# Transformer block with two attention kinds and routed mixture of experts

A Trainium2 kernel in Tile, and a series of changes to it. Each change is traced through the code, then its result is given.

The kernel normalises 512 rows of x, projects them to queries, keys and values, runs differential and stick-breaking attention, adds the output projection to x, routes each row to two of 32 experts and adds their outputs. Float32 operands are split into a high and a low F32R part, so TensorE forms each projection as three products accumulated in PSUM. A `Weave` object interleaves matmul bundles with later steps: `wv.chain` makes a function due a number of ticks after the step that queued it. PSUM tags have two banks each, SBUF pools are stacked on the left and right sides and later pools reuse released bytes, and expert weights stream through a ring of slots. Tile derives every semaphore from the accesses to tiles and keeps a tile's slot until its last accessor is done.

## The inputs

The reference program's inputs, by name, type and shape:

~~~text
x: float32 [1, 512, 1024]
g_attn: float32 [1, 1024]
w_in: float32 [1, 1024, 3072]
qn_g: float32 [1, 64]
kn_g: float32 [1, 64]
lam_q1: float32 [1, 64]
lam_k1: float32 [1, 64]
lam_q2: float32 [1, 64]
lam_k2: float32 [1, 64]
subln_g: float32 [1, 128]
sb_out_g: float32 [1, 64]
rel_bias: float32 [32, 4]
w_o: float32 [1, 1024, 1024]
g_ffn: float32 [1, 1024]
w_router_g: float32 [1, 1024, 4]
b_router_g: float32 [1, 4]
w_router_e: float32 [1, 1024, 32]
b_router_e: float32 [1, 32]
w1: float32 [1, 32, 1024, 512]
w3: float32 [1, 32, 1024, 512]
w2: float32 [1, 32, 512, 1024]
~~~

## The kernel

This version passes the check below. Parts that the changes do not touch are left out, as marked.

~~~python
from contextlib import ExitStack
import numpy as np
import concourse.bass as bass
import concourse.tile as tile
from concourse import mybir
from concourse._compat import with_exitstack
F32 = mybir.dt.float32
F32R = mybir.dt.float32r
BF16 = mybir.dt.bfloat16
I32 = mybir.dt.int32
U32 = mybir.dt.uint32
AF = mybir.ActivationFunctionType
ALU = mybir.AluOpType
AX = mybir.AxisListType
PSUM = bass.MemoryType.PSUM
DRAM = bass.MemoryType.DRAM
P = 128
SEQ = 512
D = 1024
NT = SEQ // P
KC = D // P
NE = 32
HID = 512
SLOTS = 64
EPS = 1e-6
BIG = 1e30
class Weave:
    def __init__(self):
        self.gens, self.due, self.tick = [], [], 0
    def add(self, gen):
        self.gens.append(gen)
    def later(self, n, fn):
        self.due.append((self.tick + n, fn))
    def chain(self, *stages):
        n = 0
        for d, fn in stages:
            n += d
            self.later(n, fn)
# ... lines 39 to 51 left out
    def fill(self, n):
        for _ in range(n):
            self.step()
    def flush(self):
        while self.due:
            now, self.due = sorted(self.due, key=lambda d: d[0]), []
            for _, fn in now:
                fn()
@with_exitstack
def tile_block(ctx: ExitStack, tc: tile.TileContext, a: dict, out: bass.AP):
    nc = tc.nc
    const = ctx.enter_context(tc.tile_pool(name="const", bufs=1, side="left"))
    dram = ctx.enter_context(tc.tile_pool(name="dram", bufs=1, space=DRAM))
    psum = ctx.enter_context(tc.tile_pool(name="psum", bufs=2, space=PSUM))
    def bank(tag, shape=(P, 512), name=None):
        return psum.tile(list(shape), F32, tag=tag, name=name or f"ps_{tag}")
    pool_w8 = tc.alloc_tile_pool(name="w8", bufs=1, side="left", reuse_waits="tile")
    pool_q8 = tc.alloc_tile_pool(name="q8", bufs=1, side="left", reuse_waits="tile")
    pool_raw = tc.alloc_tile_pool(name="raw", bufs=1, side="left", reuse_waits="tile")
    pool_at = tc.alloc_tile_pool(name="at", bufs=1, side="left", reuse_waits="tile")
    pool_mx = tc.alloc_tile_pool(name="mx", bufs=1, side="right", reuse_waits="tile")
    mixh = pool_mx.tile([P, NT, KC, P], F32R, name="mixh")
    mixl = pool_mx.tile([P, NT, KC, P], F32R, name="mixl")
    pool_mx.seal()
    pool_ht = tc.alloc_tile_pool(name="ht", bufs=1, side="right", reuse_waits="tile")
# ... lines 77 to 81 left out
    def quad(tag, dt=F32R):
        return pool_q8.tile([P, 2, 2, SEQ], dt, tag=tag, name=tag, bufs=2)
# ... lines 84 to 91 left out
    COLS = {}
# ... lines 93 to 96 left out
    ORDER = [(g, n, j) for g in ("da", "sb") for j in range(2) for n in ("q", "k", "v")]
    N_IN = len(ORDER)
    KF = 6
    PIECES = [(i, w_in[:, k:k + 2, COLS[c]:COLS[c] + 256], k // 2) for i, c in enumerate(ORDER)
# ... lines 101 to 104 left out
    def load_w():
        if len(raw) < len(PIECES):
            i, src, n = PIECES[len(raw)]
            raw[i, n] = pool_raw.tile([P, 2, 256], F32, tag="w_raw", name="w_raw", bufs=4)
            nc.sync.dma_start(raw[i, n], src)
    def split_pieces(i, eng):
        wh = pool_w8.tile([P, 2048], F32R, tag="w_h", name="w_h", bufs=2)
        wl = pool_w8.tile([P, 2048], F32R, tag="w_l", name="w_l", bufs=2)
        if i == N_IN + 4:
            wh, wl = (w.rearrange("p (k c) -> p k c", k=2) for w in (wh, wl))
            part = lambda w, n: w[:, :, 256 * n:256 * n + 256]
        else:
            wh, wl = (w.rearrange("p (k c) -> p k c", c=256) for w in (wh, wl))
            part = lambda w, n: w[:, 2 * n:2 * n + 2]
        split[i] = (wh, wl)
        def high(n):
            nc.scalar.copy(part(wh, n), raw[i, n])
        def low(n):
            eng.tensor_tensor(part(wl, n), raw[i, n], part(wh, n).bitcast(F32), op=ALU.subtract)
            load_w()
        return [lambda f=f, n=n: f(n) for j, _, n in PIECES if j == i for f in (high, low)]
    nc.sync.dma_start(x_t[0], x_in[0])
    ga = a["g_attn"]
    nc.scalar.dma_start(g_all, bass.AP(tensor=ga.tensor, offset=ga.offset, ap=[[0, P], [1, D]]))
    gqk = const.tile([P, 2], F32, name="gqk")
    gsub = const.tile([P, 1], F32, name="gsub")
    gsb = const.tile([P, 1], F32, name="gsb")
    col = lambda ap, n: bass.AP(tensor=ap.tensor, offset=ap.offset, ap=[[1, n], [1, 1]])
    load_w()
    load_w()
    nc.sync.dma_start(x_t[1], x_in[1])
    load_w()
    load_w()
    for t in range(2, NT):
        nc.sync.dma_start(x_t[t], x_in[t])
    for m in range(2):
        rows = slice(64 * m, 64 * m + 64)
        nc.sync.dma_start(gqk[rows, 0:1], col(a["qn_g"], 64))
        nc.sync.dma_start(gqk[rows, 1:2], col(a["kn_g"], 64))
    ident = const.tile([P, P], F32, name="ident")
    ones_f = const.tile([P, P], F32, name="ones_f")
    nc.vector.memset(ones_f, 1.0)
    nc.gpsimd.affine_select(ident, ones_f, pattern=[[1, P]], compare_op=ALU.is_equal, fill=0.0,
                            base=0, channel_multiplier=-1)
    neg_half = const.tile([P, 8], F32, name="neg_half")
    nc.gpsimd.memset(neg_half, -0.5)
    def rstd_of(dst, ss, n, w):
        nc.vector.tensor_scalar(ss, ss, 1.0 / n, EPS, op0=ALU.mult, op1=ALU.add)
        nc.gpsimd.tensor_tensor(dst, ss, neg_half[:, :w], op=ALU.pow)
    hTh = pool_ht.tile([P, NT, KC, P], F32R, name="hTh")
    hTl = pool_ht.tile([P, NT, KC, P], F32R, name="hTl")
    sqs = [quad("kh", F32).rearrange("p a b c -> p a (b c)") for _ in range(2)]
    sqs = [sqs[t // 2][:, t % 2] for t in range(NT)]
    rs0 = const.tile([P, NT], F32, name="rs0")
    def square(t):
        ss = const.tile([P, 1], F32, tag="ss1", name="ss1", bufs=2)
        nc.scalar.activation(sqs[t], x_t[t], AF.Square, accum_out=ss)
        rstd_of(rs0[:, t:t + 1], ss, D, 1)
    def scale(t):
        for h in range(2):
            cs = slice(h * 512, h * 512 + 512)
            nc.vector.scalar_tensor_tensor(sqs[t][:, cs], x_t[t][:, cs], rs0[:, t:t + 1], g_all[:, cs],
                                           op0=ALU.mult, op1=ALU.mult)
    def turn_x(t, *between):
        for h in range(2):
            pb = bank("tr")
            for k in range(4):
                c = (4 * h + k) * P
                nc.tensor.transpose(pb[:, k * P:(k + 1) * P], sqs[t][:, c:c + P], ident)
            ph = pb.rearrange("p (k t) -> p k t", k=4)
            dh = hTh[:, t, 4 * h:4 * h + 4]
            nc.scalar.copy(dh, ph)
            for f in between[h:h + 1]:
                f()
            nc.vector.tensor_tensor(hTl[:, t, 4 * h:4 * h + 4], ph, dh.bitcast(F32),
                                    op=ALU.subtract)
    first = split_pieces(0, nc.gpsimd)
    high, low = first[0::2], first[1::2]
    square(0)
    high[0](), high[1](), low[0]()
    scale(0)
    square(1)
    low[1]()
    turn_x(0, high[2], high[3])
    low[2](), low[3]()
    scale(1)
    square(2)
    lamv = pool_at.tile([P, 4, 64], F32, name="lamv")
    rb = pool_at.tile([32, 4], F32, name="rb")
    bt = pool_q8.tile([P, 4, 512], F32, tag="bt", name="bt")
    vdram = dram.tile([4, P, 640], F32, name="vdram")
    def small_loads():
        nc.sync.dma_start(rb, a["rel_bias"])
        nc.sync.dma_start(oh_rel, a["rel_onehot"])
        for m in range(2):
            nc.sync.dma_start(gsb[64 * m:64 * m + 64], col(a["sb_out_g"], 64))
        nc.sync.dma_start(gsub, col(a["subln_g"], 128))
        for i, n in enumerate(("lam_q1", "lam_k1", "lam_q2", "lam_k2")):
            s = a[n]
            nc.sync.dma_start(lamv[:, i], bass.AP(tensor=s.tensor, offset=s.offset, ap=[[0, P], [1, 64]]))
    def bias_rows():
        nc.vector.tensor_scalar(gsub, gsub, 0.8, None, op0=ALU.mult)
        for c0, c1 in ((0, 512), (512, 640)):
            pb = bank("o")
            nc.tensor.matmul(pb[:4, :c1 - c0], lhsT=rb, rhs=oh_rel[:, c0:c1], start=True, stop=True)
            nc.scalar.mul(vneg[:, c0:c1], pb[:4, :c1 - c0], -1.0)
        nc.sync.dma_start(vdram, vneg.unsqueeze(1).to_broadcast([4, P, 640]))
    def with_split(i, bundles, at=(5, 6, 7, 8, 9, 10, 11, 12)):
        todo = None
        for n, b in enumerate(bundles):
            if n == at[0]:
                todo = split_pieces(i + 1, nc.vector)
            if n in at and todo:
                todo.pop(0)()
            yield b
        for f in todo or []:
            f()
    def rows_bundles(lh, ll, w, t0, pb, order, first_k=True, last_k=True):
        wh, wl = w
        for u in range(2):
            for n, k in enumerate(order):
                st, sp = first_k and n + u == 0, last_k and n == len(order) - 1 and u == 1
                for x, y, first, last in ((ll, wh, st, False), (lh, wl, False, False), (lh, wh, False, sp)):
                    nc.tensor.matmul(pb[:, u], lhsT=x[:, t0 + u, k], rhs=y[:, k], start=first, stop=last,
                                     skip_group_check=True)
                if n % 2 == 1:
                    yield
    def cols_bundles(w, c, pb):
        wh, wl = w
        cs = slice(c * P, (c + 1) * P)
        for k in range(KC):
            nc.tensor.matmul(pb, lhsT=wl[:, k, cs], rhs=hTh[:, :, k], start=(k == 0), stop=False)
            nc.tensor.matmul(pb, lhsT=wh[:, k, cs], rhs=hTl[:, :, k], start=False, stop=False)
            nc.tensor.matmul(pb, lhsT=wh[:, k, cs], rhs=hTh[:, :, k], start=False, stop=(k == KC - 1))
            if k == KC - 1:
                return
            yield
    def halves(e):
        return slice(64 * e, 64 * e + 64), slice(64 - 64 * e, 128 - 64 * e)
    def put_q(qs, src, gain=None):
        g = [1.0 if gain is None else gain[halves(e)[0]] for e in range(2)]
        for e in range(2):
            hi, lo = halves(e)
            nc.scalar.activation(qs(hi, e), src(hi), AF.Copy, scale=g[e])
        def low():
            for e in range(2):
                hi, lo = halves(e)
                nc.vector.scalar_tensor_tensor(qs(lo, e), src(hi), g[e], qs(hi, e).bitcast(F32), op0=ALU.mult,
                                               op1=ALU.subtract)
        wv.chain((1, low))
    def put_k(kh, kl, src, gain=None):
        g = [1.0 if gain is None else gain[halves(e)[0]] for e in range(2)]
        for e in range(2):
            hi, lo = halves(e)
            nc.scalar.activation(kh(hi, e), src(hi), AF.Copy, scale=g[e])
        def low():
            for e in range(2):
                hi, lo = halves(e)
                nc.vector.scalar_tensor_tensor(kl(hi, e), src(hi), g[e], kh(hi, e).bitcast(F32), op0=ALU.mult,
                                               op1=ALU.subtract)
        def twin():
            for e in range(2):
                hi, lo = halves(e)
                nc.scalar.copy(kh(lo, e), kh(hi, e).bitcast(F32))
                nc.vector.tensor_copy(kl(lo, e), kl(hi, e).bitcast(F32))
        wv.chain((1, low), (1, twin))
    def make_v(i, res):
        v = pool_at.tile([P, NT, 256], F32, tag="v", name="v", bufs=2)
        res["v"] = v
        for t0 in (0, 2):
            pb = bank("mm", (P, 2, 256))
            yield from rows_bundles(hTh, hTl, split[i], t0, pb, range(KC))
            nc.scalar.copy(v[:, t0:t0 + 2], pb)
# ... lines 278 to 291 left out
    def make_da(i, n, res):
# ... lines 293 to 296 left out
        for t0 in (0, 2):
# ... lines 298 to 300 left out
            sq = pool_at.tile([P, 8, 64], F32, tag="qn", name="qn", bufs=2)
            ss = const.tile([P, 8], F32, tag="ss8", name="ss8", bufs=2)
            rs = const.tile([P, 8], F32, tag="rs8", name="rs8", bufs=2)
            nc.scalar.activation(sq, flat, AF.Square)
            def total(ss=ss, sq=sq, rs=rs):
                nc.vector.reduce_sum(ss, sq, axis=AX.X)
                rstd_of(rs, ss, 64, 8)
            def norm(sq=sq, flat=flat, rs=rs):
                nc.vector.tensor_tensor(sq, flat, rs.unsqueeze(2).to_broadcast([P, 8, 64]), op=ALU.mult)
            def turn(t0=t0, sq=sq):
                sqf = sq.rearrange("p (u h g) d -> p u h (g d)", u=2, h=2)
                pt = bank("tr", (P, 2, 256))
                for h in range(2):
                    for u in range(2):
                        nc.tensor.transpose(pt[:, h, u * P:(u + 1) * P], sqf[:, u, h], ident)
                cs = slice(t0 * P, (t0 + 2) * P)
                src = lambda rows: pt[rows]
                if n == "q":
                    put_q(lambda r, e: res["q"][r, e, :, cs], src, gqk[:, 0:1])
                else:
                    put_k(lambda r, e: res["k"][0][r, e, :, cs], lambda r, e: res["k"][1][r, e, :, cs], src,
                          gqk[:, 1:2])
            wv.chain((1, total), (4, norm), (7, turn))
    def mix_out(*parts):
        for dh, dl, pb, gain in parts:
            nc.scalar.activation(dh, pb, AF.Copy, scale=gain)
        def low():
            for dh, dl, pb, gain in parts:
                nc.vector.scalar_tensor_tensor(dl, pb, gain, dh.bitcast(F32), op0=ALU.mult, op1=ALU.subtract)
        wv.chain((1, low))
    def scores(r, c, e, i):
        n = (i + 1) * P
        kh, kl = r["k"]
        q = r["q"][:, e, c, i * P:(i + 1) * P]
        pb = bank("sc")
        nc.tensor.matmul(pb[:, :n], lhsT=q, rhs=kl[:, e, c, :n], start=True, stop=False)
        nc.tensor.matmul(pb[:, :n], lhsT=q, rhs=kh[:, e, c, :n], start=False, stop=True)
        return pb
    def transposed(src, i, pool):
        n = (i + 1) * P
        pb = bank("tr")
        for j in range(i + 1):
            nc.tensor.transpose(pb[:, j * P:(j + 1) * P], src[:, j * P:(j + 1) * P], ident)
        dst = pool.tile([P, NT, P], F32, tag="pT", name="pT", bufs=3)
        nc.scalar.copy(dst[:, :i + 1], pb[:, :n].rearrange("p (j t) -> p j t", t=P))
        return dst
    def head_norm(o, src, sq, groups, width, after, gap=6):
        ss = const.tile([P, 8], F32, tag="ho", name="ho", bufs=2)[:, :groups]
        rs = const.tile([P, 8], F32, tag="hr", name="hr", bufs=2)[:, :groups]
        nc.scalar.activation(sq, src, AF.Square)
        def total():
            nc.vector.reduce_sum(ss, sq, axis=AX.X)
            rstd_of(rs, ss, width, groups)
        def norm():
            nc.vector.tensor_tensor(o, src, rs.unsqueeze(2).to_broadcast([P, groups, width]), op=ALU.mult)
        wv.chain((1, total), (4, norm), (gap, after))
    def sb_tasks(pool, j, r, rows):
        sigs, ats, pos = {}, {}, {}
        def weights(c, i, e):
            n = (i + 1) * P
            z = scores(r, c, e, i)
            sig, nsig = (pool.tile([P, SEQ + 1], F32, tag="p", name="p", bufs=8) for _ in range(2))
            nc.scalar.activation(nsig[:, :n], z[:, :n], AF.Sigmoid, scale=-0.125)
            nc.scalar.activation(sig[:, :n], z[:, :n], AF.Sigmoid, scale=0.125)
            nc.gpsimd.memset(nsig[:, n:n + 1], 1.0)
            nc.gpsimd.affine_select(nsig[:, i * P:n], nsig[:, i * P:n], pattern=[[-1, P]],
                                    compare_op=ALU.is_gt, fill=1.0, base=0, channel_multiplier=1)
            nc.gpsimd.affine_select(sig[:, i * P:n], sig[:, i * P:n], pattern=[[-1, P]],
                                    compare_op=ALU.is_gt, fill=0.0, base=0, channel_multiplier=1)
            rev = nsig[:, n::-1]
            nc.vector.tensor_tensor_scan(rev, rev, ones_f[:, 0:1].to_broadcast([P, n + 1]), 1.0,
                                         op0=ALU.mult, op1=ALU.mult)
            nc.gpsimd.tensor_tensor(sig[:, :n], sig[:, :n], nsig[:, 1:n + 1], op=ALU.mult)
            sigs[c, i, e] = sig
        def values(c, i, e):
            if (i, e) == (rows[c][0], 0):
                pos[c] = bank("o", (P, NT, 2, 64))
            at = ats.pop((c, i, e))
            for s in range(i + 1):
                for u in range(2):
                    nc.tensor.matmul(pos[c][64 * u:64 * u + 64, i, e], lhsT=at[:, s, 64 * u:64 * u + 64],
                                     rhs=r["v"][:, s, P * c + 64 * e:P * c + 64 * e + 64], start=(s == 0),
                                     stop=(s == i))
            if (i, e) == (rows[c][-1], 1):
                o = pool_at.tile([P, 8, 64], F32, tag="on", name="on", bufs=2)
                def turn():
                    pb = bank("tr")
                    for t in range(NT):
                        nc.tensor.transpose(pb[:, t * P:(t + 1) * P],
                                            o[:, 2 * t:2 * t + 2].rearrange("p e d -> p (e d)"), ident)
                    ck = 4 + 2 * j + c
                    mix_out((mixh[:, :, ck], mixl[:, :, ck], pb.rearrange("p (t q) -> p t q", q=P), gsb))
                head_norm(o, pos[c].rearrange("p t e d -> p (t e) d"), o, 8, 64, turn, 3 if c == 1 else 6)
        def turn_w(c, i, e):
            ats[c, i, e] = transposed(sigs.pop((c, i, e)), i, pool)
        return [(weights, None, turn_w, values, (c, i, e)) for c in range(2) for i in rows[c] for e in range(2)]
    neg_lam = const.tile([P, 1], F32, name="neg_lam")
    def make_lambda():
        s2 = const.tile([P, 2], F32, name="lam_s")
        lp = const.tile([P, 64], F32, name="lam_p")
        for i in range(2):
            nc.vector.scalar_tensor_tensor(lp, lamv[:, 2 * i], 1.0, lamv[:, 2 * i + 1], op0=ALU.mult,
                                           op1=ALU.mult, accum_out=s2[:, i:i + 1])
        nc.scalar.activation(s2, s2, AF.Exp)
        nc.vector.tensor_tensor(neg_lam, s2[:, 1:2], s2[:, 0:1], op=ALU.subtract)
        nc.vector.tensor_scalar(neg_lam, neg_lam, -0.2, None, op0=ALU.add)
    def da_tasks(pool, j, r):
        ps, ws, rcs, pos, outs = {}, {}, {}, {}, {}
        def weights(i, h):
            n = (i + 1) * P
            mn = const.tile([P, 2], F32, tag="mn", name="mn", bufs=4)
            sm = const.tile([P, 2], F32, tag="sm", name="sm", bufs=4)
            rc = const.tile([P, 2], F32, tag="rc", name="rc", bufs=4)
            cf = const.tile([P, 1], F32, tag="cf", name="cf", bufs=4)
            p = []
            for m in range(2):
                z = scores(r, h, m, i)
                e = pool.tile([P, SEQ + 1], F32, tag="p", name="p", bufs=8)
                nc.vector.tensor_tensor_reduce(e[:, :n], z[:, :n], bt[:, 2 * j + h, 384 - i * P:512],
                                               scale=1.0, scalar=3e38, op0=ALU.add, op1=ALU.min,
                                               accum_out=mn[:, m:m + 1])
                nc.scalar.activation(e[:, :n], e[:, :n], AF.Exp, bias=mn[:, m:m + 1], scale=-1.0,
                                     accum_out=sm[:, m:m + 1])
                p.append(e)
            ps[i, h] = (p, sm, rc, cf)
        def combine(i, h):
            n = (i + 1) * P
            p, sm, rc, cf = ps[i, h]
            nc.vector.reciprocal(rc, sm)
            nc.vector.scalar_tensor_tensor(cf, sm[:, 0:1], neg_lam, rc[:, 1:2], op0=ALU.mult, op1=ALU.mult)
            nc.vector.scalar_tensor_tensor(p[0][:, :n], p[1][:, :n], cf, p[0][:, :n], op0=ALU.mult,
                                           op1=ALU.add)
        def turn_w(i, h):
            ws[i, h] = transposed(ps[i, h][0][0], i, pool)
        def values(i, h):
            if i % 2 == 0 and h == 0:
                pos[i // 2] = bank("o", (P, 2, 2, P))
                outs[i // 2] = pool_at.tile([P, 2, 2, P], F32, tag="on", name="on", bufs=2)
# ... lines 439 to 444 left out
            if i % 2 == 1 and h == 1:
                o4 = outs[i // 2].rearrange("p h u d -> p (h u) d")
                sq = pool.tile([P, 4, P], F32, tag="osq", name="osq", bufs=1)
                def turn():
                    pb = bank("tr", (P, 2, 2, P))
                    for hh in range(2):
                        for u in range(2):
                            nc.tensor.transpose(pb[:, hh, u], o4[:, 2 * hh + u], ident)
                    ts_ = slice(i - 1, i + 1)
                    mix_out(*((mixh[:, ts_, 2 * j + hh], mixl[:, ts_, 2 * j + hh], pb[:, hh], gsub)
                              for hh in range(2)))
# ... lines 456 to 481 left out
    NP = NE // 2
# ... lines 483 to 487 left out
    def slot_tile(i):
        pool, tag, bufs = slots[i % len(slots)]
        return pools[pool].tile([P, 2048], F32, tag=tag, name=tag, bufs=bufs)
    def ring_tile():
        ring[0] += 1
        return slot_tile(ring[0] - 1)
    def load_parts(p):
        keys = [(n, h, e) for n in ("w1", "w3", "w2") for h in range(2) for e in range(2)]
        t = {}
        for n, h, e in keys:
            t[n, h, e] = ring_tile()
            if n != "w2":
                nc.sync.dma_start(t[n, h, e], (w1 if n == "w1" else w3)[2 * p + e, h])
            else:
                src = w2c if p == NP - 1 else w2
                nc.sync.dma_start(t[n, h, e].rearrange("p (j d) -> p j d", j=4 if p == NP - 1 else 2),
                                  src[2 * p + e, h])
            yield t
        yield t
    loads = load_parts(0)
    x_tile = []
    def open_x():
        pool_ht.release()
        pools["xs"] = tc.alloc_tile_pool(name="xs", bufs=1, side="right", reuse_waits="tile")
        xs = pools["xs"].tile([P, NT, D], F32, name="xs")
        for t in range(NT):
            nc.sync.dma_start(xs[:, t], x_in[t])
        x_tile.append(xs)
        next(loads), next(loads)
        pools["xs"].seal()
    def add_x(t0, nt, c0, pb):
        w = 512 // nt
        acc = x_tile[0][:, t0:t0 + nt, c0:c0 + w]
        nc.vector.tensor_tensor(acc, pb, acc, op=ALU.add)
    def out_first(c):
        if c == 0:
            open_x()
        for t0 in (0, 2):
            pb = bank("mm", (P, 2, 256))
            yield from rows_bundles(mixh, mixl, split[N_IN + c], t0, pb, range(KF))
            add_x(t0, 2, 256 * c, pb)
    for c in range(4):
        wv.add(with_split(N_IN + c, out_first(c), at=(2, 3, 4, 5, 6, 7, 8, 9)))
    pool_w = tc.alloc_tile_pool(name="pw", bufs=1, side="left", reuse_waits="tile")
# ... lines 532 to 538 left out
    turn_x(2)
    scale(3)
    wv.fill(4)
    turn_x(3)
    wv.fill(8)
    bias_rows()
    wv.fill(8)
    nc.sync.dma_start(bt, bass.AP(tensor=vdram.tensor, offset=vdram.offset + 127,
                                    ap=[[639, P], [640 * P, 4], [1, 512]]))
    wv.fill(20)
    nc.vector.memset(bt[0:64, :, 448:512], BIG)
    make_lambda()
    wv.fill(2)
    up, down = tuple(range(NT)), tuple(reversed(range(NT)))
    tasks = (da_tasks(pool_w, 0, res["da", 0]) + da_tasks(pool_w, 1, res["da", 1])
             + sb_tasks(pool_w, 0, res["sb", 0], (up, up)) + sb_tasks(pool_w, 1, res["sb", 1], (up, down)))
    attention(tasks, lambda n: 6 if n < 16 else 2 if n < 32 else 3 if n < 48 else 2, lambda n: 3)
    while wv.step():
        pass
    wv.flush()
    xs = x_tile[0]
    h2h = mixh.rearrange("p t (h r) q -> p t h (r q)", h=2)
    h2l = mixl.rearrange("p t (h r) q -> p t h (r q)", h=2)
    pool_w.release()
    pool_at.release()
    pool_r = tc.alloc_tile_pool(name="rt", bufs=1, side="left", reuse_waits="tile")
    pools["n"] = tc.alloc_tile_pool(name="experts", bufs=1, side="right", reuse_waits="tile")
    gfp = pools["n"].tile([P, 2, 4], F32, name="gfp")
    nc.sync.dma_start(gfp, a["g_ffn"][0].rearrange("(h p r) -> p h r", h=2, p=P))
    wr = pool_r.tile([P, KC, 36], F32, name="wr")
    rbias = pool_r.tile([P, 36], F32, name="rbias")
    raw_r = {}
    for n, c0, w in (("w_router_g", 0, 4), ("w_router_e", 4, 32)):
        raw_r[n] = pool_r.tile([P, 2, 4 * w], F32, name=f"raw_{n}")
        nc.sync.dma_start(raw_r[n], a[n][0].rearrange("(h p r) c -> p h (r c)", h=2, p=P))
    for s, c0, n in ((a["b_router_g"], 0, 4), (a["b_router_e"], 4, 32)):
        nc.sync.dma_start(rbias[:, c0:c0 + n], bass.AP(tensor=s.tensor, offset=s.offset, ap=[[0, P], [1, n]]))
    for tiles in loads:
        pass
    for n, c0, w in (("w_router_g", 0, 4), ("w_router_e", 4, 32)):
        nc.vector.tensor_tensor(wr[:, :, c0:c0 + w], raw_r[n].rearrange("p h (r c) -> p (h r) c", r=4),
                                gfp.rearrange("p h r -> p (h r)").unsqueeze(2).to_broadcast([P, KC, w]),
                                op=ALU.mult)
    small = lambda shape, name, dt=F32: pools["n"].tile(list(shape), dt, name=name)
    tmp = lambda shape, name, dt=F32: pool_r.tile(list(shape), dt, name=name)
    desc = tmp([P, 4], "desc")
    nc.gpsimd.iota(desc, pattern=[[-1, 4]], base=4, channel_multiplier=0, allow_small_or_imprecise_dtypes=True)
    iota_e = tmp([P, NE], "iota_e")
    nc.gpsimd.iota(iota_e, pattern=[[1, NE]], base=0, channel_multiplier=0, allow_small_or_imprecise_dtypes=True)
    iota_s = small([P, SLOTS], "iota_s")
    nc.gpsimd.iota(iota_s, pattern=[[1, SLOTS]], base=1, channel_multiplier=0, allow_small_or_imprecise_dtypes=True)
    before = tmp([P, P], "before", BF16)
    nc.gpsimd.affine_select(before, ones_f, pattern=[[1, P]], compare_op=ALU.is_gt, fill=0.0,
                            base=0, channel_multiplier=-1)
    ones_b = tmp([P, P], "ones_b", BF16)
    nc.gpsimd.memset(ones_b, 1.0)
    turner = small([P, NT, P + 4], "turner", F32R)
    nc.gpsimd.tensor_copy(turner[:, :, :P], ident.unsqueeze(1).to_broadcast([P, NT, P]))
    x2T = {}
    lg = pool_r.tile([P, NT, 36], F32, name="lg")
    ssq = pool_r.tile([P, NT, 2], F32, name="ssq")
    rstd2 = pool_r.tile([P, NT], F32, name="rstd2")
    oh0 = pools["n"].tile([P, NT, 2, SLOTS], F32R, tag="oh", name="oh", bufs=1)
    sq2 = oh0.rearrange("p t e s -> p (t e s)")
    def half_done(t, h):
        xh = xs[:, t, h * 512:(h + 1) * 512]
        nc.scalar.activation(sq2, xh, AF.Square, accum_out=ssq[:, t, h:h + 1])
        pb = bank("tr")
        xp = xh.rearrange("p (b r) -> p r b", r=4)
        for r in range(4):
            nc.tensor.transpose(pb[:, r * P:(r + 1) * P], xp[:, r], ident)
        x2T[2 * t + h] = pool_raw.tile([P, 4, P], F32, tag="w_raw", name="x2T", bufs=4)
        nc.scalar.copy(x2T[2 * t + h], pb.rearrange("p (k t) -> p k t", k=4))
    def norm_done(t):
        ss = const.tile([P, 1], F32, tag="ss1", name="ss1", bufs=2)
        nc.vector.tensor_tensor(ss, ssq[:, t, 0:1], ssq[:, t, 1:2], op=ALU.add)
        rstd_of(rstd2[:, t:t + 1], ss, D, 1)
    def logits(t):
        pl = bank("sc", (P, 36))
        for k in range(KC):
            nc.tensor.matmul(pl, lhsT=x2T[2 * t + k // 4][:, k % 4], rhs=wr[:, k], start=(k == 0), stop=(k == KC - 1))
        nc.vector.scalar_tensor_tensor(lg[:, t], pl, rstd2[:, t:t + 1], rbias, op0=ALU.mult, op1=ALU.add)
    def make_h2(t):
        src = [xs[:, t, h * 512:(h + 1) * 512].rearrange("p (b r) -> p r b", r=4) for h in range(2)]
        hi, lo = ([m[:, t, h].rearrange("p (r b) -> p r b", r=4) for h in range(2)] for m in (h2h, h2l))
        for h in range(2):
            nc.scalar.activation(hi[h], src[h], AF.Copy, scale=rstd2[:, t:t + 1])
        for h in range(2):
            nc.vector.scalar_tensor_tensor(lo[h], src[h], rstd2[:, t:t + 1], hi[h].bitcast(F32), op0=ALU.mult,
                                           op1=ALU.subtract)
    def out_last(t):
        wh, wl = split[N_IN + 4]
        for h in range(2):
            pb = bank("mm")
            for k in range(2):
                for x, y in ((mixl, wh), (mixh, wl), (mixh, wh)):
                    nc.tensor.matmul(pb, lhsT=x[:, t, KF + k], rhs=y[:, k, 512 * h:512 * h + 512],
                                     start=(k == 0 and x is mixl), stop=(k == 1 and x is mixh and y is wh))
            add_x(t, 1, 512 * h, pb)
# ... lines 638 to 646 left out
    def route(t):
        s = slice(t, t + 1)
        nc.vector.reduce_max(gm[:, s], lg[:, t, 0:4], axis=AX.X)
        nc.vector.scalar_tensor_tensor(eq[:, t], lg[:, t, 0:4], gm[:, s], desc, op0=ALU.is_ge, op1=ALU.mult)
        nc.vector.reduce_max(gi[:, s], eq[:, t], axis=AX.X)
        nc.vector.tensor_scalar(pen[:, t], eq[:, t], gi[:, s], -1.0, op0=ALU.is_equal, op1=ALU.add)
        nc.vector.scalar_tensor_tensor(le[:, t].rearrange("p (g e) -> p g e", g=4),
                                       pen[:, t].unsqueeze(2).to_broadcast([P, 4, 8]), BIG, lge[:, t],
                                       op0=ALU.mult, op1=ALU.add)
        nc.vector.max(m8[:, t], le[:, t])
        nc.vector.max_index(i8[:, t], m8[:, t], le[:, t])
        nc.vector.tensor_copy(idx[:, t], i8[:, t, 0:2])
        nc.vector.tensor_scalar(a1[:, t], iota_e, idx[:, t, 0:1], None, op0=ALU.is_equal)
        nc.vector.scalar_tensor_tensor(act[:, t], iota_e, idx[:, t, 1:2], a1[:, t], op0=ALU.is_equal, op1=ALU.add)
    def count(t):
        for s in range(t):
            nc.tensor.matmul(pr[:, t], lhsT=ones_b, rhs=act[:, s], start=(s == 0), stop=False)
        nc.tensor.matmul(pr[:, t], lhsT=before, rhs=act[:, t], start=(t == 0), stop=True)
    def place(t):
        nc.vector.scalar_tensor_tensor(rank[:, t], pr[:, t], 1.0, act[:, t], op0=ALU.add, op1=ALU.mult)
    def match(oh, rk, ts_):
        n = ts_.stop - ts_.start
        nc.vector.tensor_tensor(oh[:, ts_], rk[:, ts_].unsqueeze(3).to_broadcast([P, n, 2, SLOTS]),
                                iota_s.unsqueeze(1).unsqueeze(1).to_broadcast([P, n, 2, SLOTS]), op=ALU.is_equal)
    def turn_x2(t):
        half_done(t, 0), half_done(t, 1)
        norm_done(t)
    out_last(0)
    out_last(1)
    turn_x2(0)
    out_last(2)
    logits(0)
    turn_x2(1)
    make_h2(0)
    route(0)
    out_last(3)
    logits(1)
    turn_x2(2)
    make_h2(1)
    route(1)
    turn_x2(3)
    logits(2)
    make_h2(2)
    count(0), count(1)
    place(0), place(1)
    route(2)
    make_h2(3)
    logits(3)
    count(2)
    place(2)
    route(3)
    count(3)
    ahead = load_parts(1)
    for _ in range(4):
        next(ahead)
    match(oh0, rank[:, :, 0:2], slice(0, 3))
    place(3)
    match(oh0, rank[:, :, 0:2], slice(3, 4))
    for s in range(NT):
        nc.tensor.matmul(pr[:, NT], lhsT=ones_b, rhs=act[:, s], start=(s == 0), stop=(s == NT - 1))
    ge = tmp([P, NT, 4], "ge")
    gs, e2, den = tmp([P, NT], "gs"), tmp([P, NT, 2], "e2"), tmp([P, NT], "den")
    gate, a2 = tmp([P, NT, NE], "gate"), tmp([P, NT, NE], "a2")
    nc.vector.tensor_tensor(ge, lg[:, :, 0:4], gm.unsqueeze(2).to_broadcast([P, NT, 4]), op=ALU.subtract)
    nc.vector.tensor_tensor(e2[:, :, 0], m8[:, :, 1], m8[:, :, 0], op=ALU.subtract)
    nc.scalar.activation(ge, ge, AF.Exp)
    nc.scalar.activation(e2[:, :, 0], e2[:, :, 0], AF.Exp)
    nc.vector.tensor_tensor(a2, act, a1, op=ALU.subtract)
    nc.vector.reduce_sum(gs, ge, axis=AX.X)
    nc.vector.scalar_tensor_tensor(den, e2[:, :, 0], 1.0, gs, op0=ALU.add, op1=ALU.mult)
    nc.vector.reciprocal(den, den)
    nc.vector.tensor_tensor(e2[:, :, 1], e2[:, :, 0], den, op=ALU.mult)
    nc.vector.tensor_tensor(a1, a1, den.unsqueeze(2).to_broadcast([P, NT, NE]), op=ALU.mult)
    nc.vector.tensor_tensor(a2, a2, e2[:, :, 1:2].to_broadcast([P, NT, NE]), op=ALU.mult)
    nc.vector.tensor_tensor(gate, a1, a2, op=ALU.add)
    gate_hl = small([P, NT, NE, 2], "gate_hl", F32R)
    nc.vector.tensor_copy(gate_hl[:, :, :, 0], gate)
    nc.vector.tensor_tensor(gate_hl[:, :, :, 1], gate, gate_hl[:, :, :, 0].bitcast(F32), op=ALU.subtract)
    cmax = tmp([P, 1], "cmax")
    nc.vector.reduce_max(cmax, pr[:, NT], axis=AX.X)
    cint = small([P, 1], "cint", I32)
    nc.vector.tensor_scalar(cint, cmax, -1.0, None, op0=ALU.add)
    nc.vector.tensor_scalar(cint, cint, 6, None, op0=ALU.arith_shift_right)
    pool_r.release()
    pool_raw.release()
    work = tc.alloc_tile_pool(name="work", bufs=1, side="left", reuse_waits="tile")
    def wk(tag, shape, dt=F32, bufs=1):
        return work.tile(list(shape), dt, tag=tag, name=tag, bufs=bufs)
    def one_hot(rk):
        oh = pools["n"].tile([P, NT, 2, SLOTS], F32R, tag="oh", name="oh", bufs=1)
        match(oh, rk, slice(0, NT))
        return oh
    def dispatch(oh, gt):
        ohs = [oh[:, t].rearrange("p e s -> p (e s)") for t in range(NT)]
        d = {"xt": wk("xt", [P, KC, P])}
        def gather():
            st = wk("st", [P, 2, 512])
            for h in range(2):
                pb = bank("tr")
                for t in range(NT):
                    nc.tensor.matmul(pb, lhsT=ohs[t], rhs=h2l[:, t, h], start=(t == 0), stop=False)
                    nc.tensor.matmul(pb, lhsT=ohs[t], rhs=h2h[:, t, h], start=False, stop=(t == NT - 1))
                    if t == NT - 1:
                        nc.scalar.copy(st[:, h], pb)
                    if t % 2 == 1:
                        yield
            for h in range(2):
                pb = bank("tr", (P, 4, P))
                for r in range(4):
                    nc.tensor.transpose(pb[:, r], st[:, h, r * P:(r + 1) * P], ident)
                nc.vector.tensor_tensor(d["xt"][:, 4 * h:4 * h + 4], pb,
                                        gfp[:, h].unsqueeze(2).to_broadcast([P, 4, P]), op=ALU.mult)
                yield
        def finish():
            oht = wk("oht", [P, NT, P], F32R, bufs=2)
            gsl = pools["n"].tile([P, 1], F32, tag="gsl", name="gsl", bufs=2)
            g4 = pools["n"].tile([P, NT, 4], F32, tag="g4", name="g4", bufs=2)
            nc.scalar.copy(turner[:, :, P:P + 4], gt)
            for u in range(2):
                pb = bank("tr", (P, 2, 256))
                for t in range(2):
                    nc.tensor.matmul(pb[:, t, :P + 4], lhsT=ohs[2 * u + t], rhs=turner[:, 2 * u + t], start=True,
                                     stop=True)
                nc.scalar.copy(oht[:, 2 * u:2 * u + 2], pb[:, :, :P])
                nc.vector.tensor_copy(g4[:, 2 * u:2 * u + 2], pb[:, :, P:P + 4])
            for e in range(2):
                rows = slice(64 * e, 64 * e + 64)
                nc.vector.reduce_sum(gsl[rows], g4[rows, :, 2 * e:2 * e + 2], axis=AX.XY)
            d["oht"], d["gsl"] = oht, gsl
        d["gather"], d["finish"] = gather, finish
        return d
    def hidden(t, d, fetch=None):
        xt = d["xt"]
        ph = {}
        for n in ("w1", "w3"):
# ... lines 782 to 795 left out
    def turn_hidden(sl):
        pb = bank("tr", (P, 4, P))
        for j in range(4):
            nc.tensor.transpose(pb[:, j], sl[:, j * P:(j + 1) * P], ident)
        ht = sl.rearrange("p (j t) -> p j t", j=4)
        nc.scalar.copy(ht, pb)
        return ht
    def put_y(yh, yl, py, gsl):
        nc.scalar.activation(yh, py, AF.Copy, scale=gsl)
        nc.vector.scalar_tensor_tensor(yl, py, gsl, yh.bitcast(F32), op0=ALU.mult, op1=ALU.subtract)
    def new_y():
        return wk("yh", [P, 2, 512], F32R), wk("yl", [P, 2, 512], F32R)
    def outputs(t, ht, gsl, fetch=None):
        py = [bank("sc") for _ in range(2)]
        for h in range(2):
# ... lines 811 to 822 left out
    def combine_half(y, oht, c, store=False):
        yh, yl = y
        for t_ in range(NT):
            pc = bank("o")
            nc.tensor.matmul(pc, lhsT=oht[:, t_], rhs=yl[:, c], start=True, stop=False)
            nc.tensor.matmul(pc, lhsT=oht[:, t_], rhs=yh[:, c], start=False, stop=True)
            acc = xs[:, t_, c * 512:(c + 1) * 512]
            nc.vector.tensor_tensor(acc, pc, acc, op=ALU.add)
            if store:
                nc.sync.dma_start(out[0, t_ * P:(t_ + 1) * P, c * 512:(c + 1) * 512], acc)
            yield
# ... lines 834 to 836 left out
        def spare():
            turn[0] += 1
            return slot_tile(ring[0] + spares[(turn[0] - 1) % len(spares)])
# ... lines 840 to 850 left out
                    def fetch(n, h, e):
                        t[n, h, e] = spare()
                        if n == "w2":
                            nc.sync.dma_start(t[n, h, e].rearrange("p (j d) -> p j d", j=2),
                                              w2[bass.ds(iv * 2 + e, 1), h].rearrange("o p j d -> p (o j) d"))
                        else:
                            src = w1 if n == "w1" else w3
                            nc.sync.dma_start(t[n, h, e],
                                              src[bass.ds(iv * 2 + e, 1), h].rearrange("o p f -> p (o f)"))
# ... lines 860 to 863 left out
    def run(*gens):
        gens = list(gens)
        while gens:
            for g in list(gens):
                try:
                    next(g)
                except StopIteration:
                    gens.remove(g)
    def pair_dispatch(p):
        oh = one_hot(rank[:, :, 2 * p:2 * p + 2]) if p else oh0
        return dispatch(oh, gate_hl[:, :, 2 * p:2 * p + 2].bitcast(F32).rearrange("p t e h -> p t (e h)"))
# ... lines 875 to 920 left out
_STARTS = [(-511, 15), (-90, 14), (-63, 13), (-45, 12), (-31, 11), (-22, 10), (-15, 9), (-11, 8),
# ... lines 922 to 924 left out
def rel_onehot():
    rel = np.arange(-511, 129)
    oh = np.zeros((32, 640), np.float32)
    for i, (s, b) in enumerate(_STARTS):
        e = _STARTS[i + 1][0] if i + 1 < len(_STARTS) else 129
        oh[b, (rel >= s) & (rel < e)] = 1.0
    return oh
_INS = ['x', 'g_attn', 'w_in', 'qn_g', 'kn_g', 'lam_q1', 'lam_k1', 'lam_q2', 'lam_k2', 'subln_g',
        'sb_out_g', 'rel_bias', 'w_o', 'g_ffn', 'w_router_g', 'b_router_g', 'w_router_e', 'b_router_e',
        'w1', 'w3', 'w2']
def kernel(**inputs):
# ... lines 936 to 941 left out
    for n, v in data.items():
        arrays[f"in_{n}"] = v
        aps[n] = nc.dram_tensor(f"in_{n}", v.shape, mybir.dt.from_np(v.dtype), kind="ExternalInput").ap()
    out = nc.dram_tensor("out", (1, SEQ, D), F32, kind="ExternalOutput").ap()
# ... lines 946 to 950 left out
~~~

## The check

Each version is built for the chip and then run in the instruction-level simulator with its race detector on. The run must end, and the outputs must be finite and agree with the reference within bounds. A version can fail by a data race (a PSUM bank conflict among them), a semaphore race, a deadlock, NaN or inf, wrong values, a read of memory that it has not written, or a refusal by the build. The simulator fills memory that was never written with NaN and refuses most reads of bytes that still belong to an earlier tile. Tile gives a tile its slot at its first write; tiles of one tag take their slots in the order in which the code first writes them, while other ready work may be reordered; a deadlock over slots is found when the kernel is built.

## Change 1, to the kernel above

~~~diff
--- before.py
+++ after.py
@@ -178,6 +178,7 @@
                 f()
             nc.vector.tensor_tensor(hTl[:, t, 4 * h:4 * h + 4], ph, dh.bitcast(F32),
                                     op=ALU.subtract)
+    nc.gpsimd.tensor_scalar(gqk[:, 0:1], gqk[:, 0:1], -0.125, None, op0=ALU.mult)
     first = split_pieces(0, nc.gpsimd)
     high, low = first[0::2], first[1::2]
     square(0)
@@ -320,7 +321,7 @@
                 else:
                     put_k(lambda r, e: res["k"][0][r, e, :, cs], lambda r, e: res["k"][1][r, e, :, cs], src,
                           gqk[:, 1:2])
-            wv.chain((1, total), (4, norm), (7, turn))
+            wv.chain((1, total), (4, norm), (3, turn))
     def mix_out(*parts):
         for dh, dl, pb, gain in parts:
             nc.scalar.activation(dh, pb, AF.Copy, scale=gain)
~~~

The change multiplies gqk[:, 0:1] by -0.125 in place on GpSimd before the first split, and schedules turn in make_da three steps after norm instead of seven. Two things are to be checked: whether the query gain that put_q reads carries the factor -0.125 exactly once over the whole kernel, and whether the earlier turn keeps the slot order of the tr banks and qn tiles free of a deadlock.

`bias_rows` writes `vneg` with `nc.scalar.mul(..., -1.0)`, so `bt` holds the negated bias. `weights` in `da_tasks` adds z and `bt`, takes the row minimum into `mn` and applies `AF.Exp` with `bias=mn` and `scale=-1.0`, which gives exp(mn - z - bt). That is a softmax of score plus bias only when z is -0.125 times q·k, and the kernel above is correct with these lines, so its z already carries the factor. The new line follows the four loads of `gqk` and precedes every `put_q`. The gain enters linearly, in `AF.Copy` with `scale=g[e]` and in `low`, so z becomes -0.125 × -0.125 = +1/64 of q·k. The factor is applied twice.

`norm` is due at step 5 and `turn` at step 8, so `sq` is normalised before it is transposed. The readers of `pt` need no later tr bank, and the qn slot is freed sooner; no circle arises.

The minimum still bounds the exponent at 0, so the weights stay finite, but they fall where q·k rises, and `mixh` and the output carry wrong values.

Verdict: it gives wrong values.

Result: the version gave wrong values.

~~~text
output 0 (1, 512, 1024): relative error 1.278e+00 (under 2e-2 is asked for); farthest at (0, 466, 662): 97.31417083740234 for -29.067033767700195
~~~

## Change 2, to the kernel above

~~~diff
--- before.py
+++ after.py
@@ -563,8 +563,12 @@
     pool_at.release()
     pool_r = tc.alloc_tile_pool(name="rt", bufs=1, side="left", reuse_waits="tile")
     pools["n"] = tc.alloc_tile_pool(name="experts", bufs=1, side="right", reuse_waits="tile")
-    gfp = pools["n"].tile([P, 2, 4], F32, name="gfp")
+    gfp = pool_r.tile([P, 2, 4], F32, name="gfp")
     nc.sync.dma_start(gfp, a["g_ffn"][0].rearrange("(h p r) -> p h r", h=2, p=P))
+    h2t = pool_r.tile([P, D], F32, name="h2t")
+    gf_bc = h2t
+    gf = a["g_ffn"]
+    nc.sync.dma_start(gf_bc, bass.AP(tensor=gf.tensor, offset=gf.offset, ap=[[0, P], [1, D]]))
     wr = pool_r.tile([P, KC, 36], F32, name="wr")
     rbias = pool_r.tile([P, 36], F32, name="rbias")
     raw_r = {}
@@ -575,6 +579,8 @@
         nc.sync.dma_start(rbias[:, c0:c0 + n], bass.AP(tensor=s.tensor, offset=s.offset, ap=[[0, P], [1, n]]))
     for tiles in loads:
         pass
+    gf_all = pool_r.tile([P, 2, 4, P], F32, name="gf_all")
+    nc.gpsimd.tensor_copy(gf_all, gf_bc.rearrange("p (h b r) -> p h r b", h=2, r=4))
     for n, c0, w in (("w_router_g", 0, 4), ("w_router_e", 4, 32)):
         nc.vector.tensor_tensor(wr[:, :, c0:c0 + w], raw_r[n].rearrange("p h (r c) -> p (h r) c", r=4),
                                 gfp.rearrange("p h r -> p (h r)").unsqueeze(2).to_broadcast([P, KC, w]),
@@ -618,14 +624,17 @@
         for k in range(KC):
             nc.tensor.matmul(pl, lhsT=x2T[2 * t + k // 4][:, k % 4], rhs=wr[:, k], start=(k == 0), stop=(k == KC - 1))
         nc.vector.scalar_tensor_tensor(lg[:, t], pl, rstd2[:, t:t + 1], rbias, op0=ALU.mult, op1=ALU.add)
-    def make_h2(t):
-        src = [xs[:, t, h * 512:(h + 1) * 512].rearrange("p (b r) -> p r b", r=4) for h in range(2)]
-        hi, lo = ([m[:, t, h].rearrange("p (r b) -> p r b", r=4) for h in range(2)] for m in (h2h, h2l))
+    def make_h2(t, eng):
+        hs = h2t.rearrange("p (h c) -> p h c", h=2)
         for h in range(2):
-            nc.scalar.activation(hi[h], src[h], AF.Copy, scale=rstd2[:, t:t + 1])
+            nc.vector.scalar_tensor_tensor(
+                hs[:, h].rearrange("p (r b) -> p r b", r=4),
+                xs[:, t, h * 512:(h + 1) * 512].rearrange("p (b r) -> p r b", r=4),
+                rstd2[:, t:t + 1], gf_all[:, h], op0=ALU.mult, op1=ALU.mult)
         for h in range(2):
-            nc.vector.scalar_tensor_tensor(lo[h], src[h], rstd2[:, t:t + 1], hi[h].bitcast(F32), op0=ALU.mult,
-                                           op1=ALU.subtract)
+            nc.scalar.copy(h2h[:, t, h], hs[:, h])
+        for h in range(2):
+            eng.tensor_tensor(h2l[:, t, h], hs[:, h], h2h[:, t, h].bitcast(F32), op=ALU.subtract)
     def out_last(t):
         wh, wl = split[N_IN + 4]
         for h in range(2):
@@ -677,28 +686,30 @@
     out_last(2)
     logits(0)
     turn_x2(1)
-    make_h2(0)
     route(0)
+    make_h2(0, nc.gpsimd)
     out_last(3)
+    count(0)
     logits(1)
     turn_x2(2)
-    make_h2(1)
+    place(0)
     route(1)
+    make_h2(1, nc.gpsimd)
     turn_x2(3)
+    count(1)
     logits(2)
-    make_h2(2)
-    count(0), count(1)
-    place(0), place(1)
+    place(1)
+    make_h2(2, nc.gpsimd)
     route(2)
-    make_h2(3)
     logits(3)
+    make_h2(3, nc.vector)
     count(2)
-    place(2)
     route(3)
     count(3)
     ahead = load_parts(1)
     for _ in range(4):
         next(ahead)
+    place(2)
     match(oh0, rank[:, :, 0:2], slice(0, 3))
     place(3)
     match(oh0, rank[:, :, 0:2], slice(3, 4))
@@ -754,8 +765,7 @@
                 pb = bank("tr", (P, 4, P))
                 for r in range(4):
                     nc.tensor.transpose(pb[:, r], st[:, h, r * P:(r + 1) * P], ident)
-                nc.vector.tensor_tensor(d["xt"][:, 4 * h:4 * h + 4], pb,
-                                        gfp[:, h].unsqueeze(2).to_broadcast([P, 4, P]), op=ALU.mult)
+                nc.scalar.copy(d["xt"][:, 4 * h:4 * h + 4], pb)
                 yield
         def finish():
             oht = wk("oht", [P, NT, P], F32R, bufs=2)
~~~

The change applies the ffn gain in make_h2 through h2t and gf_all instead of in gather, moves gfp into pool_r, and reorders the routing calls. Two things are to be checked: whether gfp, gf_all and h2t have no reader after pool_r.release(), and whether each content of h2t, gf_bc included, is fully read before the next make_h2 overwrites it.

The printed reads of `gfp` end with the product into `wr`; `gather` now uses `nc.scalar.copy(d["xt"][:, 4 * h:4 * h + 4], pb)`. `gf_all` and `h2t` are read by four `make_h2` calls, all before `pool_r.release()`. The `h2h` and `h2l` that `gather` reads are views of `mixh` and `mixl` in `pool_mx`. The gain meets the same element: `gf_all[:, h, r, b]` holds index 512h + 4b + r, which `gfp` held at partition b. Nothing in `pool_r` is needed later.

`gf_bc` is `h2t` itself. The GpSimd copy reads all 1024 columns, and the first `make_h2` writes the same tile, so Tile makes its VectorE writes wait for that read. In each call `nc.scalar.copy` and `eng.tensor_tensor` read both halves, and the next call's writes wait for both readers on whichever engine they run.

For each t the code runs `turn_x2`, `logits`, `route`, `count`, `place` in that order, and `turn_x2(t)` before `make_h2(t)`. `place(2)` precedes the match over rows 0 to 2, and `place(3)` the one over row 3, so `rank` is written where it is read.

Verdict: it passes the check.

Result: the version passed the check.

## Change 3, on top of change 2

~~~diff
--- before.py
+++ after.py
@@ -320,7 +320,7 @@
                 else:
                     put_k(lambda r, e: res["k"][0][r, e, :, cs], lambda r, e: res["k"][1][r, e, :, cs], src,
                           gqk[:, 1:2])
-            wv.chain((1, total), (4, norm), (7, turn))
+            wv.chain((2, total), (4, norm), (6, turn))
     def mix_out(*parts):
         for dh, dl, pb, gain in parts:
             nc.scalar.activation(dh, pb, AF.Copy, scale=gain)
~~~

The change runs total and norm in make_da one step later and leaves turn at the same step after the square. Two things are to be checked: whether norm's read of flat is issued before the code first writes the tile that needs the same mm bank, and whether the ss8, rs8 and qn tiles stay valid in their two slots until their last readers.

`total` is now due at step 2 after the square, `norm` at 6 and `turn` at 12. A tile of `rows_bundles` over KC = 8 yields 2 × 4 = 8 times, and tag mm has two banks, so the bank under `flat` comes round only after the eight bundles of the next tile; `norm` is due before that. Tile also frees the bank only after every accessor. `norm` needs `flat`, `sq` and `rs`, and none of them needs a later mm bank, so the wait always ends.

The closures bind their own tiles, as in `def norm(sq=sq, flat=flat, rs=rs)`. `ss` is written and last read inside `total`. `rs` is written by `rstd_of` at step 2 and last read by `norm` at step 6. `total` reads the squares in `sq` before `norm` overwrites them, and `turn` transposes `sq` at step 12, six steps after `norm`.

Each tag has two slots, and no reader of an older tile depends on a newer one of its tag. Every slot therefore empties, and each reader meets its own data.

Verdict: it passes the check.

Result: the version passed the check.

## Change 4, to the kernel above

~~~diff
--- before.py
+++ after.py
@@ -130,6 +130,10 @@
     gsub = const.tile([P, 1], F32, name="gsub")
     gsb = const.tile([P, 1], F32, name="gsb")
     col = lambda ap, n: bass.AP(tensor=ap.tensor, offset=ap.offset, ap=[[1, n], [1, 1]])
+    for m in range(2):
+        rows = slice(64 * m, 64 * m + 64)
+        nc.scalar.dma_start(gqk[rows, 0:1], col(a["qn_g"], 64))
+        nc.scalar.dma_start(gqk[rows, 1:2], col(a["kn_g"], 64))
     load_w()
     load_w()
     nc.sync.dma_start(x_t[1], x_in[1])
@@ -137,10 +141,6 @@
     load_w()
     for t in range(2, NT):
         nc.sync.dma_start(x_t[t], x_in[t])
-    for m in range(2):
-        rows = slice(64 * m, 64 * m + 64)
-        nc.sync.dma_start(gqk[rows, 0:1], col(a["qn_g"], 64))
-        nc.sync.dma_start(gqk[rows, 1:2], col(a["kn_g"], 64))
     ident = const.tile([P, P], F32, name="ident")
     ones_f = const.tile([P, P], F32, name="ones_f")
     nc.vector.memset(ones_f, 1.0)
~~~

The change issues the four small loads of gqk from the scalar queue, ahead of the first load_w calls, instead of from the sync queue after the x_t loads. Two things are to be checked: whether all four loads of gqk are still ordered before every access that uses it, and whether the loads and activations that share the scalar queue still complete without a circular wait.

The four loads, two column loads for each of two row halves, write rows 0 to 63 and 64 to 127 of both columns, which is all 128 × 2 elements of `gqk`. They move up across four `load_w()` calls and the loads of `x_t[1]` to `x_t[3]`, and none of these touches `gqk`. The printed readers, `put_q` and `put_k` with `gqk[:, 0:1]` and `gqk[:, 1:2]`, run from `turn`, far later. Tile makes them wait for each load's semaphore, whichever queue issued it. The Trainium skill, in "DMA: Bandwidth & Descriptors", says the full count of 16 means the data has landed. The four regions are disjoint and need no order among themselves.

`gqk` is a fresh tile of `const` and the sources are kernel inputs, so the four DMAs wait for no data and no slot, like the load of `g_all` before them. The activations behind them wait for sync loads: `square(0)` for `x_t[0]`, `high` for a piece of w. The first four `load_w` take the four free w_raw slots. The fifth waits for `high` and `low` of the first piece, which is already being loaded. No wait leads back to itself.

Verdict: it passes the check.

Result: the version passed the check.

## Change 5, on top of change 3

~~~diff
--- before.py
+++ after.py
@@ -710,6 +710,7 @@
     for _ in range(4):
         next(ahead)
     place(2)
+    oh0 = pools["n"].tile([P, NT, 2, SLOTS], F32R, tag="oh", name="oh", bufs=1)
     match(oh0, rank[:, :, 0:2], slice(0, 3))
     place(3)
     match(oh0, rank[:, :, 0:2], slice(3, 4))
~~~

The change binds oh0 to a new tile of tag oh, in a pool with one buffer, just before the first match. Two things are to be checked: whether every access to the earlier oh tile through sq2 precedes the first write of the new one, and whether pair_dispatch reads the tile that match filled, before one_hot takes the slot.

`sq2` was formed from the first `oh0` tile and keeps naming it after the rebinding. Its accessors are the `AF.Square` activations in `half_done`, 4 × 2 = 8 of them, and the last stands in `turn_x2(3)`, before `ahead = load_parts(1)`. They need `xs` and `ssq` and nothing of the new tile. The tag has one buffer of 2 KB, so the new tile's first write, in `match(oh0, rank[:, :, 0:2], slice(0, 3))`, waits until all eight are done. The wait ends, and the two tiles never hold the slot at the same time.

The two matches write rows 0 to 2 and row 3, all NT = 4 rows of the new tile, from `rank` rows that `place(0)` to `place(3)` have filled. `pair_dispatch` looks up `oh0` when it is called, after the rebinding, so pair 0 receives the filled tile.

Its readers are the 16 matmuls of `gather` and the four of `finish`. They need `h2l`, `h2h`, `turner` and tr banks, not a later oh tile. `one_hot` asks for the next tile of the tag, and its first write waits for those 20 reads, which can all complete.

Verdict: it passes the check.

Result: the version passed the check.
